# A change to a kernel

A Trainium2 kernel in raw Bass. Each change is traced through the code before it is run; then its result is given, and at the end why.

## The inputs

From the reference program:

~~~python
D_MODEL = 2048
BATCH = 1
SEQ = 256
DEPTH = 1
N_MIXERS = 4
HEAD_DIM = 128
N_HEADS = D_MODEL // HEAD_DIM
Q_BLOCK = 128
EPS = 1e-6
FOX_FGATE_BIAS = 2.0
MLA_Q_RANK = 512
MLA_KV_RANK = 512
MLA_NOPE = 128
MLA_ROPE = 64
MLA_V = 128
ROPE_THETA = 10000.0
SGU_CHUNK = 128
SGU_WIDTH = D_MODEL
SGU_GROUP_DIM = 128
SGU_GROUPS = SGU_WIDTH // SGU_GROUP_DIM
D_FF = 5632
CONV_WIDTH = 3
CHUNK = 64
HG_HEADS = 8
HG_DK = 128
HG_DV = 128
HG_WIDTH = HG_HEADS * HG_DV
AT_HEADS = 16
AT_DH = 64
AT_WIDTH = AT_HEADS * AT_DH
LEFT_CHUNKS = 8
BAND = (LEFT_CHUNKS + 1) * CHUNK
REL_CLIP = 256
N_REL = 2 * REL_CLIP + 1
D_FF_2 = 4 * D_MODEL
N_BRANCH = 2
D_IN = 4 * HG_WIDTH + 3 * AT_WIDTH + N_BRANCH * D_MODEL
SPLIT_POINTS = (HG_WIDTH, 2 * HG_WIDTH, 3 * HG_WIDTH, 4 * HG_WIDTH,
                4 * HG_WIDTH + AT_WIDTH, 4 * HG_WIDTH + 2 * AT_WIDTH, 4 * HG_WIDTH + 3 * AT_WIDTH)
_drawn_inputs = setup_inputs
def setup_inputs(seed=0):
    out = dict(first_inputs(seed))
    for name, value in second_inputs(seed + 1).items():
        if name != "x":
            out[name + "_2"] = value
    return out
def setup_inputs(seed=0):
    import zlib
    import numpy as np
    out = dict(_drawn_inputs(seed))
    spreads = {}
    factors = {'ffn_conv_b': 7.111,
     'hg_norm_w_2': 25.502,
     'rel_bias_2': 24.554,
     'norm_mix_w_2': 6.469,
     'norm_mlp_w_2': 16.437,
     'norm_final_w_2': 7.393}
    for name, (base, spread) in spreads.items():
        noise = np.random.default_rng([zlib.crc32(name.encode()), seed]).standard_normal(out[name].shape)
        drawn = base * np.exp(spread * noise) if base else spread * noise
        out[name] = __import__('jax').numpy.asarray(drawn.astype(out[name].dtype))
    for name, factor in factors.items():
        out[name] = (out[name] * factor).astype(out[name].dtype)
    return out
~~~

## The kernel

This version passes the check below. Parts that the changes do not touch are left out, as marked.

~~~python
from contextlib import ExitStack
import numpy as np
import concourse.bass as bass
from concourse import mybir
ALU = mybir.AluOpType
ACT = mybir.ActivationFunctionType
AX_X, AX_XY = mybir.AxisListType.X, mybir.AxisListType.XY
F32 = mybir.dt.float32
F32R = mybir.dt.float32r
U8 = mybir.dt.uint8
P = 128
T = 256
TT = T // P
D = 2048
KT = D // P
# ... lines 16 to 18 left out
JT = CW // P
RING = 4
AHEAD = RING - 1
SLOT_K = 2
SPC = KT // SLOT_K
NCH = D // CW
FOX_H = 16
GROUPS = FOX_H // JT
# ... lines 27 to 38 left out
G_MIX, G_FFN, G_MIX2, G_MLP2, G_FQ, G_FK, G_LB, G_END = 0, 16, 32, 48, 64, 65, 66, 82
# ... lines 40 to 68 left out
def build_program(nc, a, out):
    with ExitStack() as ctx:
# ... lines 71 to 77 left out
        A_hi, A_lo = sb("A_hi", [P, KT, T], F32R), sb("A_lo", [P, KT, T], F32R)
        B_hi, B_lo = sb("B_hi", [P, KT, T], F32R), sb("B_lo", [P, KT, T], F32R)
# ... lines 80 to 132 left out
        turned, turn_act, turn_dve = sem("turned"), sem("turn_act"), sem("turn_dve")
# ... lines 134 to 146 left out
        half_block, half_sent, half_back, half_scaled = (
            sem("half_block"), sem("half_sent"), sem("half_back"), sem("half_scaled"))
# ... lines 149 to 151 left out
        mixed_hi, mixed_lo = sem("mixed_hi"), sem("mixed_lo")
# ... lines 153 to 173 left out
        R7 = R6 + rounds(NCH * SPC)
        B7 = rounds(SPC + NCH * JT // SLOT_K)
        R_END = R7 + FFN2 * B7
        F1 = rounds(3 * SPC)
        U1 = rounds(2 * SPC)
        U2 = rounds(SPC)
        TN_X, TN_RES1, TN_VALUE, TN_DOWN1 = 0, 4, 8, 9
        TN_HG = TN_DOWN1 + 4
        TN_MERGE, TN_RES2, TN_FFN2 = TN_HG + 6, TN_HG + 10, TN_HG + 14
# ... lines 183 to 192 stand in the diff
                  + [4 * HG_W + k * AT_W + CW for k in range(3)] + GATE_COL[3:])
        HG_AT = [18, 54]
        AT_AT = [93, 137]
        def hg_step(p):
            for g, b in enumerate(HG_AT):
                if p == b:
                    return g, "turn_q", 0
                if p == b + 2:
                    return g, "turn_f", 0
# ... lines 202 to 208 left out
        def at_steps(p):
            steps = []
            for g, b in enumerate(AT_AT):
                for j in range(8):
                    for kind, at in (("mix", 2 * j + 5), ("turn_p", 2 * j + 3), ("score", 2 * j + 1)):
                        if p == b + at:
                            steps.append((kind, g, j))
                for j in range(0, 8, 2):
                    if p == b + 2 * j - 1:
# ... lines 218 to 224 stand in the diff
                    if p == begun[j] + after[kind]]
        stage_q, stage_k = unit(0), unit(1)
        v_sb, sq_sb = unit(2), unit(3)
        qT, kT = unit(4)[:, 0:T], unit(4)[:, T:2 * T]
        cum = unit(5)[0:FOX_H, 0:T]
        logf = unit(5)[:, 2 * T:2 * T + TT * FOX_H].rearrange("p (t c) -> p t c", t=TT)
        until = unit(5)[:, 3 * T:4 * T]
        fw_raw = unit(6)[:, 0:256]
        f_lin = unit(6)[0:2 * FOX_H, 320:320 + T]
        f_logit, f_abs = unit(6)[:, 256:288], unit(6)[:, 288:320]
        fw = C_hi[:, 0:2, :].rearrange("p j t -> p (j t)").rearrange("p (k n) -> p k n", k=KT)
        fw_hi, fw_lo = fw[:, :, 0:FOX_H], fw[:, :, FOX_H:2 * FOX_H]
        gates = scratch[:, 9:15, :].rearrange("p u c -> p (u c)").rearrange("p (h b c) -> p h b c", h=FOX_H, b=3)
        level_rows = unit(7)
        qk_rows = nc.dram_tensor("qk_rows", (2, P, 1024), F32, kind="Internal").ap()
        fox_x, fox_q, fox_k = unit(6), unit(8), unit(5)
        at_x, at_q, at_k = (unit(1), unit(0)), unit(13), unit(14)
        cum_rows = nc.dram_tensor("cum_rows", (FOX_H, 3, P), F32, kind="Internal").ap()
# ... lines 243 to 247 left out
        up_rows = nc.dram_tensor("up_rows", (P, 1024), F32, kind="Internal").ap()
        v_pad = scratch[:, 2:4, :].rearrange("p t (h d) -> p t h d", d=P)
        biased = scratch[:, 4:6, :].rearrange("p u c -> p (u c)").rearrange("p (h t) -> p h t", t=T)
        rel_rows = scratch[:, 11:13, :].rearrange("p u c -> p (u c)").rearrange("p (h t) -> p h t", t=T)
        q2T, k2T = unit(6)[:, 0:T], unit(6)[:, T:3 * T].rearrange("p (u t) -> p u t", u=2)
        h_q, h_k, run, rest = unit(4), unit(5), unit(6), unit(7)
        h_v, h_g = unit(8), unit(9)
        Z = [unit(10), unit(11)]
        near, far = unit(12), unit(13)[:, 0:CW]
# ... lines 257 to 262 stand in the diff
            return u.rearrange("p (b j t q) -> p t j b q", b=4, j=JT, t=TT)[:, t]
        def of_quads(u, j):
            return u.rearrange("p (a j t q) -> p j t a q", a=4, j=JT, t=TT)[:, j]
        def block_columns(u, t):
            return u.rearrange("p (b j t q) -> p t b j q", b=4, j=JT, t=TT)[:, t]
        def tokens(u):
            return u.rearrange("p (t a q) -> p t a q", t=TT, a=4)
        def from_quads(u):
            return u.rearrange("p (a m q) -> p m a q", a=4, m=JT * TT)
# ... lines 272 to 274 left out
        def _(sp):
# ... lines 276 to 304 left out
            for p, (c, k) in enumerate(OUT1):
# ... lines 306 to 352 left out
        def _(pe):
            def gemm(R, p, hi, lo, kp, banks, first, last, late=None, half=None):
                pe.wait_ge(w_lo_ready, RING * R + p + 1)
                ring = p % RING
                for t in range(TT):
                    if late and t == 1:
                        pe.wait_ge(*late)
                    for kk in range(SLOT_K):
# ... lines 361 to 365 left out
                        m = pe.matmul(o, lo[:, kt, ts], wh, start=False, stop=last and kk == SLOT_K - 1)
# ... lines 367 to 369 left out
            def turn(src, n):
                pe.wait_ge(turn_act, n)
                pe.wait_ge(turn_dve, n)
                for j in range(JT):
                    for t in range(TT):
                        m = pe.transpose(turn_ps[:, j * T + t * P:j * T + (t + 1) * P], src(t, j), ident)
                m.then_inc(turned, 1)
            def halves(u):
                return lambda t, j: u[:, t * CW + j * P:t * CW + (j + 1) * P]
            def chunk_of_resid(c):
                return lambda t, j: resid[:, t, c * CW + j * P:c * CW + (j + 1) * P]
            def turn_pair(j0, done):
                for j in (j0, j0 + 1):
                    for t in range(TT):
                        m = pe.transpose(acc[:, 4 + j, t * P:(t + 1) * P], chunk_of_resid(0)(t, j), ident)
# ... lines 385 to 391 left out
            def gemm_first():
                for kk in range(SLOT_K):
# ... lines 394 to 396 left out
                    for t in range(TT):
                        pe.matmul(acc[:, BK[0][t], :], A_hi[:, kk, t * P:(t + 1) * P], wh, start=kk == 0, stop=False)
                    pe.wait_ge((w0_lo, w_lo_ready)[kk], 1)
                    for t in range(TT):
                        pe.matmul(acc[:, BK[0][t], :], A_hi[:, kk, t * P:(t + 1) * P], wl, start=False, stop=False)
                    pe.wait_ge(early_lo, kk + 1)
                    for t in range(TT):
                        m = pe.matmul(acc[:, BK[0][t], :], A_lo[:, kk, t * P:(t + 1) * P], wh, start=False, stop=False)
# ... lines 405 to 411 left out
            def first_steps(p):
# ... lines 413 to 415 left out
                if p == 1:
                    pe.wait_ge(turn_dve, TN_X + 1)
                if p in (1, 2, 3):
                    pe.wait_ge(x_in[p], 16)
                    turn(chunk_of_resid(p), TN_X + p)
                if p in (2, 4):
                    pe.wait_ge(turn_dve, TN_X + 1 + p // 2)
                if p == 4:
                    turn_tabs()
                if p == 6:
                    pe.wait_ge(turn_dve, NCH)
                if p == 9:
                    pe.wait_ge(f_lo, 1)
                    pe.wait_ge(tabs_kept, 1)
                    o = acc[0:2 * FOX_H, 6, 0:T]
                    for kt in range(KT):
                        pe.matmul(o, fw[:, kt, :], A_hi[:, kt, :], start=kt == 0, stop=False)
                        m = pe.matmul(o, fw[:, kt, :], A_lo[:, kt, :], start=False, stop=kt == KT - 1)
                    m.then_inc(f_turned, 1)
                if p == 11:
                    pe.wait_ge(f_kept, 1)
                    for t in range(TT):
                        m = pe.transpose(acc[:, 6, T + 2 * t * FOX_H:T + 2 * (t + 1) * FOX_H],
                                         f_lin[:, t * P:(t + 1) * P], ident[0:2 * FOX_H, 0:2 * FOX_H])
# ... lines 440 to 442 left out
            def cumulate():
                pe.wait_ge(log_f, 1)
                pe.wait_ge(late_in, 16)
                pe.matmul(acc[0:FOX_H, 7, 0:T], logf[:, 0, :], until, start=True, stop=False)
                pe.matmul(acc[0:FOX_H, 7, P:T], logf[:, 1, :], until[:, 0:P], start=False, stop=True).then_inc(cum_turned, 1)
# ... lines 448 to 459 left out
            def fox_step(kind, g, j):
# ... lines 461 to 466 left out
                if kind == "mix":
                    pe.wait_ge(probs_kept, n + 1)
                    pe.wait_ge(mixed_lo, n)
                    pe.wait_ge(z1_out, 3 * g + 3)
                    v = halves(v_sb)
                    pe.matmul(acc[:, 5, 0:T], v(0, j), pT[:, 0:T], start=True, stop=False)
                    pe.matmul(acc[:, 5, P:T], v(1, j), pT[:, T:T + P], start=False, stop=True).then_inc(mixed, 1)
            def fox_pass(R, g, first=False):
                for p in range(3 * SPC):
# ... lines 476 to 490 left out
                    gemm(R, p, A_hi, A_lo, s, BK[c % 2], s == 0, s == SPC - 1, late, z1_half if s == SPC - 1 else None)
# ... lines 492 to 495 left out
            for p, (c, k) in enumerate(OUT1):
                for kind, j in fox_steps(p, last=True):
                    fox_step(kind, GROUPS - 1, j)
                late = None
                if k == 0:
                    if c == 0:
                        pe.wait_ge(z1_first, 3 * GROUPS)
                        late = z1_out, 3 * GROUPS
                    elif c > 1:
# ... lines 505 to 512 stand in the diff
                    c, s = divmod(p, SPC)
# ... lines 514 to 525 stand in the diff
            def downs(R, p0, banks, free, ready, steps=None, operand=(C_hi, C_lo)):
                for q in range(2 * NCH):
                    n, s = divmod(q, 2)
                    if steps:
                        steps(q)
                    if q == 0:
                        pe.wait_ge(*ready)
                    if s == 0 and free[n]:
                        pe.wait_ge(*free[n])
# ... lines 535 to 539 left out
            def last_value(q):
                if q == 2:
                    pe.wait_ge(up1_out, 2 * FFN1)
                    turn(halves(up_q), TN_VALUE)
            def down1_steps(q):
                if q >= 3 and q % 2 == 1:
                    m = (q - 3) // 2
                    pe.wait_ge(down1_out, 4 * (FFN1 - 1) + m + 1)
                    turn(chunk_of_resid(m), TN_DOWN1 + m)
# ... lines 549 to 551 left out
            downs(R4 - 2, 0, D1_LAST, [None, (down1_out, 4 * (FFN1 - 1) - 1), (down1_out, 4 * (FFN1 - 1) + 1), (down1_out, 4 * (FFN1 - 1))], (gated, FFN1),
                  down1_steps, (B_hi, B_lo))
            def level(g, k):
# ... lines 555 to 559 left out
                elif k == 0:
                    pe.wait_ge(turn_dve, TN_HG + 3 * g + 2)
# ... lines 562 to 575 left out
            def hg_mix(g):
                pe.wait_ge(lv_kept, (LEVELS + 1) * (g + 1))
                pe.wait_ge(z2_out, 4 * g + 3)
                v = halves(h_v)
# ... lines 580 to 587 left out
            def at_step(kind, g, j):
                n = FOX_H + 8 * g + j
                pair = FOX_H + 4 * g + j // 2
                if kind == "score":
                    if n == FOX_H:
                        pe.wait_ge(turn_dve, TN_HG + 6)
# ... lines 594 to 598 left out
                if kind == "mix":
                    pe.wait_ge(probs_kept, n + 1)
                    pe.wait_ge(z2_out, 8 + 6 * g + 3)
                    if j % 2 == 0:
                        pe.wait_ge(mixed_lo, pair)
# ... lines 604 to 611 left out
            for p in range(Z2 * SPC):
                c, s = divmod(p, SPC)
                if p == 1:
                    pe.wait_ge(down1_out, 4 * FFN1)
                    turn(chunk_of_resid(3), TN_DOWN1 + 3)
                step = hg_step(p)
                if step:
                    g, kind, k = step
                    if kind in ("turn_q", "turn_f"):
                        f = kind == "turn_f"
                        pe.wait_ge(z2_out, 4 * g + 1 + f)
                        turn(halves(stage_k if f else stage_q), TN_HG + 3 * g + f)
# ... lines 624 to 627 left out
                    if kind == "turn_y":
                        pe.wait_ge(hg_normed, g + 1)
                        turn(halves(Z[0]), TN_HG + 3 * g + 2)
# ... lines 631 to 634 left out
                if p in (0, 2, 4, 6):
                    pe.wait_ge(turn_dve, TN_DOWN1 + p // 2 + 1)
                if s == 0 and c >= 2:
                    pe.wait_ge(z2_out, c - 1)
                gemm(R4, p, A_hi, A_lo, s, BK[c % 2], s == 0, s == SPC - 1)
            H = SPC // 2
            for p in range(NCH * SPC):
                n, s = divmod(p, SPC)
                if p == 0:
                    pe.wait_ge(z2_out, Z2 - 1)
                    pe.wait_ge(turn_dve, TN_HG + 6)
                if p == H:
                    pe.wait_ge(z2_out, Z2)
                    pe.wait_ge(mixed_lo, FOX_H + AT_H // 2)
                if s % H == 0 and n:
                    pe.wait_ge(merge_read, 2 * n - 1 + s // H)
                gemm(R5, p, B_hi, B_lo, s, BK[s // H], s % H == 0, s % H == H - 1)
            for p in range(NCH * SPC):
# ... lines 653 to 663 stand in the diff
                    else:
                        pe.wait_ge(res2_out, n - 1)
                gemm(R6, p, A_hi, A_lo, s, BK[n % 2], s == 0, s == SPC - 1)
            def ups2(R, i, first=False):
                for p in range(SPC):
# ... lines 669 to 680 stand in the diff
            ups2(R7, 0, first=True)
            def downs2(R, p0, i, operand, banks=D2_BANKS):
                downs(R, p0, banks, [None, None, None, (down2_out, 4 * i - 3)], (up2_lo, i), None, operand)
            ups2(R7 + U2, 1)
            downs2(R7 + U2, SPC, 1, (C_hi, C_lo))
            pe.wait_ge(down2_out, 3)
            with pe.Fori(2, FFN2) as i:
                R = R7 + U2 + B7 * (i - 1)
                ups2(R, i)
                downs2(R, SPC, i, (C_hi, C_lo))
                pe.wait_ge(down2_out, 4 * i - 1)
            def last_downs():
                H = NCH
                pe.wait_ge(up2_lo, FFN2)
                for q in range(H):
                    gemm(R_END - 2, q, A_hi, A_lo, q % 2, D2_LAST[q // 2], q % 2 == 0, q % 2 == 1)
                pe.wait_ge(down2_out, 4 * FFN2 - 3)
                for t in range(TT):
                    for q in range(H, 2 * NCH):
# ... lines 700 to 702 left out
                        for kk in range(SLOT_K):
                            wh, wl = (w[:, q % RING, kk * CW:(kk + 1) * CW] for w in (w_hi, w_lo))
                            kt, last = q % 2 * SLOT_K + kk, q % 2 == 1 and kk == SLOT_K - 1
                            pe.matmul(o, A_hi[:, kt, ts], wh, start=q % 2 == 0 and kk == 0, stop=False)
                            pe.matmul(o, A_hi[:, kt, ts], wl, start=False, stop=False)
                            m = pe.matmul(o, A_lo[:, kt, ts], wh, start=False, stop=last)
# ... lines 709 to 712 left out
        def _(act):
# ... lines 714 to 750 left out
            def operand_back(n, src, hi, kt, g=None):
                nth = BY_BLOCK.index(n)
                act.wait_ge(half_back, 64 * (nth + 1))
                if g is not None:
                    for j in range(JT):
                        v = src.rearrange("p (a j e) -> p j a e", a=4, j=JT)[:, j]
                        m = act.activation(v, v, ACT.Copy, scale=gain[:, g + kt + j:g + kt + j + 1])
                    chain.link(m)
                act.activation(in_tokens(hi[:, kt:kt + JT, :]), from_quads(src), ACT.Copy).then_inc(turn_act, 1)
# ... lines 760 to 770 left out
            def keep_mix(n, nth, dst):
# ... lines 772 to 777 left out
            def early_operand(j):
                return act.activation(A_hi[:, j, :], acc[:, 4 + j, 0:T], ACT.Copy,
# ... lines 780 to 796 left out
            operand(TN_X + 1, A_hi, JT, G_MIX)
# ... lines 798 to 803 left out
            def first_steps(p):
                if p in (0, 1):
                    operand(TN_X + 2 + p, A_hi, (2 + p) * JT, G_MIX)
# ... lines 807 to 810 left out
                if p == 2:
                    act.dma_start(f_bias, a["b_f"].partition_broadcast(P)).then_inc(f_in, 16)
                    act.dma_start(fw_raw.rearrange("p (k n) -> p k n", k=KT),
                                  a["w1"][:, 3 * D:3 * D + FOX_H].rearrange("(k p) n -> p k n", p=P)).then_inc(f_in, 16)
# ... lines 815 to 823 left out
                if p == 9:
                    act.wait_ge(f_turned, 1)
                    act.activation(f_lin, acc[0:2 * FOX_H, 6, 0:T], ACT.Copy).then_inc(f_kept, 1)
# ... lines 827 to 848 left out
            def fox_step(kind, g, j):
# ... lines 850 to 860 left out
                if kind == "mix":
                    keep_mix(n, n, B_hi[:, bass.ds(n, 1), :])
            def fox_pass(R, g, first=False):
                for p in range(3 * SPC):
# ... lines 865 to 873 left out
                    if s == SPC - 1:
                        if not first:
                            act.wait_ge(*((mixed, JT * g) if c == 2 else (qk_block, 2 * g - 1 + c)))
                        evacuate((stage_q, stage_k, v_sb)[c], BK[c % 2], rstd, RING * R + p + 1, z1_out,
# ... lines 878 to 880 left out
            fox_pass(R1 + F1, 1)
            with act.Fori(2, GROUPS) as g:
                fox_pass(R1 + F1 * g, g)
            for p in range(NCH * SPC):
                split(R2, p)
                for kind, j in fox_steps(p, last=True):
                    fox_step(kind, GROUPS - 1, j)
                for m in range(NCH - 1):
# ... lines 889 to 895 stand in the diff
                if not first:
                    act.wait_ge(conv_dve, n)
                act.activation(up_f.rearrange("p (m a q) -> p m a q", m=JT * TT, a=4), from_quads(up_t),
                               ACT.Copy).then_inc(up1_flat, 1)
            def conv_tap(i, half, src, dst, done):
                for j in range(JT):
                    col = JT * i + j + half * (D_FF // P)
                    m = act.activation(dst[:, j * T:(j + 1) * T], src[:, j * T:(j + 1) * T], ACT.Identity,
# ... lines 904 to 923 left out
                        act.wait_ge(gated, i)
                    conv_tap(i, 1, up_f, u_T, conv_act)
                if k == 5:
                    act.wait_ge(slot_done, RING * R)
                    gated_value(i)
            def gated_value(i, hi=C_hi):
                act.wait_ge(product, i + 1)
                act.activation(hi[:, 0:JT, :].rearrange("p k t -> p (k t)"), u_T, ACT.Copy).then_inc(gated_hi, 1)
# ... lines 932 to 937 stand in the diff
                        act.wait_ge(rstd_ready, 2)
                    if at and 1 <= p <= 6:
                        gate_step(p - 1, 0)
                    if not first and at <= p <= at + 5:
                        value_step(p - at, i - 1, R)
                    if last and p >= 2 * SPC - 2:
                        gate_step(p - 2 * SPC + 2, i)
                    if p % SPC == SPC - 1:
# ... lines 946 to 948 left out
                        if last and c:
# ... lines 950 to 967 left out
            ups1(R4 - 2 - B3, FFN1 - 1, last=True)
            for q in range(2 * NCH):
# ... lines 970 to 975 left out
                if q == 5:
                    gated_value(FFN1 - 1, B_hi)
            for q in range(2 * NCH):
                split(R4 - 2, q)
                if q >= 3 and q % 2 == 1:
                    m = (q - 3) // 2
                    operand(TN_DOWN1 + m, A_hi, m * JT, G_MIX2)
                    square(2, m)
            def keep_z2(c):
                after = RING * R4 + SPC * (c + 1)
                banks = BK[c % 2]
                if c < 8:
# ... lines 988 to 996 left out
                    evacuate((stage_q, stage_k, h_v, h_g)[k], banks, rstd, after, z2_out)
                    if k == 3:
                        act.wait_ge(turn_dve, TN_HG + 3 * g + 2)
                        act.wait_ge(z2_out, c + 1)
                        act.activation(unit(14), h_g, ACT.Sigmoid).then_inc(hg_sig, 1)
                elif 8 <= c < 11 or 14 <= c < 17:
# ... lines 1003 to 1005 left out
                    if k < 2:
                        act.wait_ge(*((qk_block, 2 * GROUPS + 1 + k) if g else (turned, on_pe(TN_HG + 5))))
                        evacuate((stage_q, stage_k)[k], banks, rstd, after, z2_out, blocks=True)
                    else:
                        act.wait_ge(slot_done, after)
                        act.wait_ge(*((mixed, FOX_H + 8) if g else (zeroed, 1)))
# ... lines 1012 to 1017 left out
                else:
# ... lines 1019 to 1023 left out
                    if c == 21:
                        act.wait_ge(masked, FOX_H + AT_H)
                    evacuate(unit(GATE_U[c - 11 if c < 14 else c - 14]), banks, rstd, after, z2_out)
            def at_step(kind, g, j):
                n = FOX_H + 8 * g + j
                pair = FOX_H + 4 * g + j // 2
# ... lines 1030 to 1042 left out
                if kind == "mix" and j % 2 == 1:
                    keep_mix(n, pair, B_hi[:, pair - 8:pair - 7, :])
            for p in range(Z2 * SPC):
                split(R4, p)
                if p == 1:
                    operand(TN_DOWN1 + 3, A_hi, 3 * JT, G_MIX2)
# ... lines 1049 to 1051 left out
                if step:
                    g, kind, k = step
                    if kind in ("turn_q", "turn_f"):
                        f = kind == "turn_f"
                        act.wait_ge(turned, on_pe(TN_HG + 3 * g + f + 1))
                        act.wait_ge(turn_dve, TN_HG + 3 * g + f)
# ... lines 1058 to 1062 left out
                        act.wait_ge(hg_mixed, g + 1)
                        act.wait_ge(hg_gated, g + 1)
                        act.activation(unit(14), pair3, ACT.Square, scale=P ** -0.5).then_inc(hg_square, 1)
                    if kind == "turn_y":
                        operand(TN_HG + 3 * g + 2, B_hi, g * JT)
                for kind, g, j in at_steps(p):
                    at_step(kind, g, j)
                if p % SPC == SPC - 1:
                    keep_z2(p // SPC)
# ... lines 1072 to 1078 stand in the diff
                    for k in range(2):
                        u = unit(GATE_U[n + NCH * k])
                        m = act.activation(u, u, ACT.Sigmoid)
                    m.then_inc(gate2_sig, 1)
# ... lines 1083 to 1094 stand in the diff
                act.activation(in_tokens(hi[:, 0:JT, :]), from_quads(block_t), ACT.Copy).then_inc(up2_hi, 1)
# ... lines 1096 to 1101 stand in the diff
                        act.wait_ge(rstd_ready, 4)
                    if not first and p == at:
                        act.wait_ge(slot_done, RING * R)
                        up2_operand(i - 1, C_hi)
                if not first:
                    act.wait_ge(up2_block, i)
                act.wait_ge(slot_done, RING * R + SPC)
                for t in range(TT):
                    m = act.activation(by_block(block_q, t), acc[:, BK[3 if first else 0][t], :].rearrange("p (j b q) -> p j b q", j=JT, b=4),
# ... lines 1111 to 1122 left out
            for q in range(2 * NCH):
                split(R_END - 4, q)
                if q == 6:
                    up2_operand(FFN2 - 1, A_hi)
# ... lines 1127 to 1154 left out
        def _(dve):
# ... lines 1156 to 1162 left out
            def operand(n, hi, lo, kt, g=None):
# ... lines 1164 to 1172 left out
                m.then_inc(turn_dve, 1)
            def operand_back(n, src, hi, lo, kt):
                dve.wait_ge(turn_act, n + 1)
                dve.tensor_tensor(in_tokens(lo[:, kt:kt + JT, :]), from_quads(src), f32(in_tokens(hi[:, kt:kt + JT, :])),
                                  ALU.subtract).then_inc(turn_dve, 1)
            def half_blocks(n, x, src, ready):
                nth = BY_BLOCK.index(n)
                dve.wait_ge(*ready)
                if nth:
                    dve.wait_ge(half_sent, 16 * nth)
# ... lines 1183 to 1185 left out
            def chunk_of_resid(c):
                return lambda t: resid[:, t, c * CW:(c + 1) * CW]
# ... lines 1188 to 1214 left out
            def keep_mix(nth, hi, lo):
                dve.wait_ge(mixed_hi, nth + 1)
                dve.tensor_tensor(lo, acc[:, 5, 0:T].unsqueeze(1), f32(hi), ALU.subtract).then_inc(mixed_lo, 1)
            def early_operand(j):
                dve.wait_ge(*((early_hi, j + 1) if j < 3 else (turn_act, 1)))
                return dve.scalar_tensor_tensor(
                    out=A_lo[:, j, :], in0=acc[:, 4 + j, 0:T], scalar=gain[:, G_MIX + j:G_MIX + j + 1],
                    in1=f32(A_hi[:, j, :]), op0=ALU.mult, op1=ALU.subtract)
# ... lines 1223 to 1231 left out
            early_operand(3).then_inc(turn_dve, 1)
            split(0, 1 - AHEAD)
            split(0, 2 - AHEAD)
            operand(TN_X + 1, A_hi, A_lo, JT, G_MIX)
            def first_steps(p):
                if p in (0, 1):
                    operand(TN_X + 2 + p, A_hi, A_lo, (2 + p) * JT, G_MIX)
# ... lines 1239 to 1256 left out
                if p == 11:
# ... lines 1258 to 1260 left out
                    for half in range(2):
                        for t in range(TT):
                            v = f_logit[:, t * FOX_H:(t + 1) * FOX_H]
                            col = T + (2 * t + half) * FOX_H
                            m = dve.scalar_tensor_tensor(out=v, in0=acc[:, 6, col:col + FOX_H], scalar=rstd[:, t:t + 1],
# ... lines 1266 to 1274 left out
                if p == 2 * SPC:
                    dve.wait_ge(const_in, 16)
                    dve.wait_ge(cum_turned, 1)
                    dve.tensor_copy(cum, acc[0:FOX_H, 7, 0:T]).then_inc(cum_kept, 1)
            def blocked_heads(u):
                return u.rearrange("p (b m q) -> p b m q", b=4, m=2 * JT)
            def head_squares(u, nth):
                dve.wait_ge(z1_out, nth)
# ... lines 1283 to 1286 left out
            def head_norm(u, nth):
                dve.wait_ge(head_rstd, nth)
# ... lines 1289 to 1291 left out
            def qk_blocks(x, u, nth):
# ... lines 1293 to 1298 left out
            def fox_step(kind, g, j):
# ... lines 1300 to 1302 left out
                if kind == "mix":
                    keep_mix(n, B_hi[:, bass.ds(n, 1), :], B_lo[:, bass.ds(n, 1), :])
            def fox_pass(R, g, first=False):
                for p in range(3 * SPC):
# ... lines 1307 to 1317 left out
                    if p == SPC + 3:
                        head_squares(stage_q, 3 * g + 1)
                    if p == SPC + 5:
                        head_norm(stage_q, 2 * g + 1)
# ... lines 1322 to 1324 left out
                        qk_blocks(fox_x, stage_q, 2 * g + 1)
# ... lines 1326 to 1329 left out
                        dve.wait_ge(head_normed, 2 * g + 2)
                        dve.wait_ge(qk_sent, 32 * g + 16)
                        qk_blocks(fox_x, stage_k, 2 * g + 2)
            fox_pass(R1, 0, first=True)
            fox_pass(R1 + F1, 1)
            for g in range(2, GROUPS):
                fox_pass(R1 + F1 * g, g)
            for p in range(NCH * SPC):
                split(R2, p)
# ... lines 1339 to 1347 stand in the diff
                        add_chunk(m, BK[m % 2], RING * R2 + p + 1, res1_out)
            def turn_blocks(n, first=False):
                dve.wait_ge(up1_out, n + 1)
                if not first:
                    dve.wait_ge(up1_sent, 16 * n)
                dve.transpose(up_x, up_q).then_inc(up1_block, 1)
            def conv_taps(i, half, d, src, dst):
                for j in range(JT):
                    col = JT * i + j + half * (D_FF // P)
# ... lines 1357 to 1377 left out
                    dve.wait_ge(conv_dve, 2 * i + 2)
                    dve.tensor_tensor(u_T, u_T, g_T, ALU.mult).then_inc(product, 1)
                if k == 5:
                    gated_low(i, C_hi, C_lo)
            def gated_low(i, hi, lo):
                dve.wait_ge(gated_hi, i + 1)
                dve.tensor_tensor(flat(lo[:, 0:JT, :]), u_T, f32(flat(hi[:, 0:JT, :])), ALU.subtract).then_inc(gated, 1)
            def ups1(R, i, first=False, at=0, last=False):
                for p in range(2 * SPC):
# ... lines 1387 to 1392 stand in the diff
                    if at and 1 <= p <= 6:
                        gate_step(p - 1, 0)
                    if not first and at <= p <= at + 5:
                        value_step(p - at, i - 1)
                    if p == SPC:
                        turn_blocks(2 * i, first)
                if first:
                    turn_blocks(1)
            def downs(R, p0, banks, done, ahead=True, steps=None, turn=None):
                for q in range(2 * NCH):
                    if ahead or q + AHEAD < 2 * NCH:
                        split(R, p0 + q)
                    if turn is not None and q == 0:
                        turn_blocks(turn)
# ... lines 1407 to 1411 left out
            def last_steps(q):
                gate_step(q + 3, FFN1 - 1)
                if q == 3:
                    dve.wait_ge(turn_act, TN_VALUE + 1)
                    chain.link(conv_taps(FFN1 - 1, 1, 1, turn_ps, u_T))
                    conv_taps(FFN1 - 1, 1, 2, turn_ps, u_T).then_inc(turn_dve, 1)
                if q == 4:
                    dve.wait_ge(turn_dve, TN_VALUE + 1)
                    dve.tensor_tensor(u_T, u_T, g_T, ALU.mult).then_inc(product, 1)
                if q == 5:
                    gated_low(FFN1 - 1, B_hi, B_lo)
            ups1(R3 + U1, 1, at=7)
            downs(R3 + U1, 2 * SPC, D1_BANKS, down1_out, steps=lambda q: gate_step(q - 1, 1), turn=3)
            with dve.Fori(2, FFN1 - 1) as i:
# ... lines 1426 to 1428 left out
                downs(R, 2 * SPC, D1_BANKS, down1_out, steps=lambda q: gate_step(q - 1, i), turn=2 * i + 1)
                chain.leave(FFN1 - 3)
            ups1(R4 - 2 - B3, FFN1 - 1, last=True)
            downs(R4 - 4, 0, D1_TURN, down1_out, steps=last_steps)
            def down1_steps(q):
                if q >= 3 and q % 2 == 1:
                    m = (q - 3) // 2
                    operand(TN_DOWN1 + m, A_hi, A_lo, m * JT, G_MIX2)
# ... lines 1437 to 1466 left out
            for p in range(Z2 * SPC):
                split(R4, p)
                if p == 1:
                    operand(TN_DOWN1 + 3, A_hi, A_lo, 3 * JT, G_MIX2)
# ... lines 1471 to 1475 left out
                if step:
                    g, kind, k = step
                    if kind == "turn_q":
# ... lines 1479 to 1481 left out
                        dve.scalar_tensor_tensor(out=h_q, in0=turn_ps, scalar=float(P) ** -0.5, in1=unit(14),
                                                 op0=ALU.mult, op1=ALU.mult).then_inc(turn_dve, 1)
                    if kind == "turn_f":
# ... lines 1485 to 1491 left out
                        dve.tensor_scalar(h_k, run, -1.0, 1.0, ALU.mult, ALU.add).then_inc(turn_dve, 1)
# ... lines 1493 to 1502 left out
                for g, b in enumerate(HG_AT):
# ... lines 1504 to 1509 left out
                    if p == b + 34:
                        operand(TN_HG + 3 * g + 2, B_hi, B_lo, g * JT)
# ... lines 1512 to 1524 left out
                for g, c in enumerate((8, 14)):
                    for k in range(2):
                        if p == SPC * (c + k + 1) + 1:
                            nth = 2 * (GROUPS + g) + k
                            dve.wait_ge(z2_out, c + k + 1)
                            qk_blocks(at_x[k], (stage_q, stage_k)[k], nth + 1)
                for kind, g, j in at_steps(p):
                    if kind == "score":
                        mask_scores(FOX_H + 8 * g + j, j % 2, lambda t: biased[:, j, (1 - t) * P:2 * P])
                    if kind == "mix" and j % 2 == 1:
                        k = 8 + 4 * g + j // 2
                        keep_mix(8 + k, B_hi[:, k:k + 1, :], B_lo[:, k:k + 1, :])
            H = SPC // 2
            for p in range(NCH * SPC):
                split(R5, p)
# ... lines 1540 to 1546 stand in the diff
                    dve.wait_ge(gate2_sig, n + 1)
                    dve.wait_ge(slot_done, RING * R5 + p + 1)
                    if k == 0 and n:
                        dve.wait_ge(half_block, BY_BLOCK.index(TN_MERGE + n - 1) + 1)
                    g3 = unit(GATE_U[n + NCH * k]).rearrange("p (t c) -> p t c", t=TT)
                    dve.tensor_tensor((stage_q, stage_k)[k].rearrange("p (t c) -> p t c", t=TT), g3,
                                      acc[:, 2 * k:2 * k + 2, :], ALU.mult).then_inc(merge_read, 1)
                    if k == 1:
                        dve.wait_ge(merge_read, 2 * n + 2)
                        dve.tensor_tensor(stage_q, stage_q, stage_k, ALU.add).then_inc(merged_out, 1)
# ... lines 1557 to 1567 stand in the diff
            def up2_operand(i, hi, lo):
                dve.wait_ge(up2_hi, i + 1)
                dve.tensor_tensor(in_tokens(lo[:, 0:JT, :]), from_quads(block_t), f32(in_tokens(hi[:, 0:JT, :])),
                                  ALU.subtract).then_inc(up2_lo, 1)
# ... lines 1572 to 1577 stand in the diff
                    if not first and p == at:
                        up2_operand(i - 1, C_hi, C_lo)
                dve.wait_ge(up2_out, i + 1)
                dve.tensor_tensor(block_q, block_q, block_q, ALU.mult).then_inc(up2_squared, 1)
                dve.wait_ge(up2_squared, i + 1)
                dve.wait_ge(*((half_sent, 16 * len(BY_BLOCK)) if first else (up2_sent, 16 * i)))
                dve.transpose(block_x, block_q).then_inc(up2_block, 1)
            ups2(R7, 0, first=True)
            ups2(R7 + U2, 1, at=6)
# ... lines 1587 to 1592 left out
            downs(R_END - 4, 0, D2_BANKS, down2_out,
                  steps=lambda q: q == 6 and up2_operand(FFN2 - 1, A_hi, A_lo))
# ... lines 1595 to 1634 left out
        def _(pool):
# ... lines 1636 to 1647 left out
            def head_norm(nth):
                pool.wait_ge(head_sums, nth + 1)
                if nth:
                    pool.wait_ge(head_normed, nth)
                inverse_root(head_rs, head_ss, 2 * JT, head_rstd)
            qk_by_quad = qk_rows.rearrange("k (a p) (b e) -> k b p a e", a=4, b=4)
            def send_blocks(nth, x):
                pool.wait_ge(qk_block, nth + 1)
                if nth > 1:
                    pool.wait_ge(qk_back, 64 * (nth - 1))
                pool.dma_start(qk_rows[nth % 2], x).then_inc(qk_sent, 16)
            def bring_blocks(nth, kept, dst):
                pool.wait_ge(qk_sent, 16 * (nth + 1))
                if kept:
                    pool.wait_ge(qk_kept, kept)
                for b in range(4):
                    pool.dma_start(dst[32 * b:32 * (b + 1), :].rearrange("p (a e) -> p a e", a=4),
                                   qk_by_quad[nth % 2, b]).then_inc(qk_back, 16)
            norm(0)
            for g in range(GROUPS):
                for k in range(2):
                    head_norm(2 * g + k)
                    send_blocks(2 * g + k, fox_x)
                    if g == 0 and k == 1:
                        pool.wait_ge(level_in, 16)
                        pool.tensor_copy(levels[:, :, :].rearrange("p l t -> p (l t)"), level_rows).then_inc(levels_made, 1)
# ... lines 1674 to 1691 stand in the diff
            pool.wait_ge(masked, FOX_H)
            pool.memset(near, 0.0).then_inc(filled, 1)
            up_by_quad = up_rows.rearrange("(a p) (b e) -> b p a e", a=4, b=4)
            for n in range(2 * FFN1 - 1):
                pool.wait_ge(up1_block, n + 1)
                if n:
                    pool.wait_ge(up1_back, 64 * n)
                pool.dma_start(up_rows, up_x).then_inc(up1_sent, 16)
                pool.wait_ge(up1_sent, 16 * (n + 1))
# ... lines 1701 to 1728 left out
            load_bias(1)
            for k in range(2):
                send_blocks(2 * GROUPS + 2 + k, at_x[k])
                bring_blocks(2 * GROUPS + 2 + k, FOX_H + AT_H // 4, (at_q, at_k)[k])
            for n in range(NCH - 1):
                half_trip(TN_MERGE + n, block_x, block_t,
                          (turn_dve, TN_MERGE + n) if n else (mixed, FOX_H + AT_H))
            pool.wait_ge(merged_out, NCH)
            pool.dma_start(gain_out, a["gain_out"].partition_broadcast(P)).then_inc(gain_in, 16)
# ... lines 1738 to 1744 stand in the diff
                    pool.wait_ge(up2_back, 64 * i)
                else:
                    pool.wait_ge(half_back, 64 * len(BY_BLOCK))
                pool.dma_start(turn_rows, block_x).then_inc(up2_sent, 16)
                pool.wait_ge(up2_sent, 16 * (i + 1))
                pool.wait_ge(*((up2_lo, i) if i else (turn_dve, TN_RES2 + 3)))
                for b in range(4):
                    pool.dma_start(block_t[32 * b:32 * (b + 1), :].rearrange("p (a e) -> p a e", a=4),
                                   rows_by_quad[b]).then_inc(up2_back, 16)
# ... lines 1754 to 1756 left out
def kernel(**inputs):
# ... lines 1758 to 1778 left out
    for name, v in arrays.items():
        v = np.ascontiguousarray(v)
        fed[f"in_{name}"] = v
        aps[name] = nc.dram_tensor(f"in_{name}", v.shape, mybir.dt.from_np(v.dtype), kind="ExternalInput").ap()
    out = nc.dram_tensor("out_h", (1, T, D), F32, kind="ExternalOutput").ap()
# ... lines 1784 to 1786 left out
~~~

## The check

Each version is built for the chip and then run in the instruction-level simulator with its race detector on. The run must end, and the outputs must be finite and agree with the reference within bounds. A version can fail by a data race, a semaphore race, a deadlock, NaN or inf, wrong values, a read of memory that it has not written, or a refusal by the build. The simulator fills memory that was never written with NaN and refuses most reads of bytes that still belong to an earlier tile.

## Change 1, to the kernel above

~~~diff
--- before.py
+++ after.py
@@ -183,10 +183,10 @@
         BY_BLOCK = [TN_RES1 + m for m in range(3)] + [TN_MERGE + n for n in range(3)] + [TN_RES2 + n for n in range(3)]
         def on_pe(n):
             return n - sum(m < n for m in BY_BLOCK)
-        OUT1 = ([(0, k) for k in range(6)] + [(1, k) for k in range(6)] + [(0, 6), (0, 7), (1, 6), (1, 7)]
+        OUT1 = ([(0, k) for k in range(6)] + [(1, k) for k in range(6)] + [(0, 6), (1, 6), (0, 7), (1, 7)]
                 + [(c, k) for c in (2, 3) for k in range(8)])
-        OUT1_END = [14, 16, 24, 32]
-        RES1_AT = [20, 23, 30]
+        OUT1_END = [15, 16, 24, 32]
+        RES1_X, RES1_AT = [15, 18, 24], [21, 25]
         GATE_COL = [4 * HG_W + 3 * AT_W + k * CW for k in range(8)]
         Z2_COL = ([k * HG_W + g * CW for g in range(2) for k in range(4)]
                   + [4 * HG_W + k * AT_W for k in range(3)] + GATE_COL[:3]
@@ -218,7 +218,7 @@
                         steps.append(("turn_qk", g, j))
             return steps
         def fox_steps(p, last=False):
-            begun = (2, 4, 5, 7) if last else (3, 5, 7, 9)
+            begun = (2, 4, 6, 8) if last else (3, 5, 7, 9)
             after = {"mix": 4, "turn_p": 2, "score": 0, "turn_qk": -1} if last else \
                     {"mix": 5, "turn_p": 2, "score": 0, "turn_qk": -2}
             return [(kind, j) for kind in ("mix", "turn_p", "score", "turn_qk") for j in range(JT)
@@ -257,6 +257,7 @@
         GATE_U = [8, 9, 10, 11, 12, 13, 14, 4]
         block_q, block_x, block_t = unit(0), unit(2), unit(3)
         turn_rows = nc.dram_tensor("turn_rows", (P, 1024), F32, kind="Internal").ap()
+        half_rows = nc.dram_tensor("half_rows", (P, 1024), F32, kind="Internal").ap()
         res1_x, res1_t = unit(6), (unit(5), unit(8), unit(5))
         gain_out = scratch[:, 4:6, :].rearrange("p u c -> p (u c)")
         def by_block(u, t):
@@ -505,8 +506,8 @@
                         pe.wait_ge(res1_out, c - 1)
                 if p == 0:
                     pe.wait_ge(mixed_lo, FOX_H - JT)
-                if p == 12:
-                    pe.wait_ge(mixed_lo, FOX_H)
+                if p in (12, 14):
+                    pe.wait_ge(mixed_lo, FOX_H - (14 - p))
                 gemm(R2, p, B_hi, B_lo, k, BK[c % 2], k == 0, k == SPC - 1, late)
             def ups1(R, i, first=False):
                 for p in range(2 * SPC):
@@ -514,12 +515,11 @@
                     if first:
                         if p == 0:
                             pe.wait_ge(res1_out, 3)
-                            pe.wait_ge(turn_dve, TN_RES1 + 3)
                         if p == 2:
                             pe.wait_ge(res1_out, 4)
-                            turn(chunk_of_resid(3), TN_RES1 + 3)
-                        if p == 6:
-                            pe.wait_ge(turn_dve, TN_RES1 + 4)
+                            turn(chunk_of_resid(3), TN_RES1)
+                        if p in (0, 2, 4, 6):
+                            pe.wait_ge(turn_dve, TN_RES1 + p // 2 + 1)
                     elif p % SPC == 0:
                         pe.wait_ge(up1_out, 2 * i - 1 + p // SPC)
                     gemm(R, p, A_hi, A_lo, s, BK[c], s == 0, s == SPC - 1)
@@ -653,11 +653,9 @@
                 n, s = divmod(p, SPC)
                 if p == 2:
                     pe.wait_ge(merged_out, NCH)
-                    turn(halves(stage_q), TN_MERGE + NCH - 1)
-                if p == 0:
-                    pe.wait_ge(turn_dve, TN_MERGE + 3)
-                if p == 6:
-                    pe.wait_ge(turn_dve, TN_MERGE + 4)
+                    turn(halves(stage_q), TN_MERGE)
+                if p in (0, 2, 4, 6):
+                    pe.wait_ge(turn_dve, TN_MERGE + p // 2 + 1)
                 if s == 0:
                     if n < 2:
                         pe.wait_ge(merge_read, 2 * NCH - 1 + n)
@@ -669,12 +667,11 @@
                     if first:
                         if p == 0:
                             pe.wait_ge(res2_out, 3)
-                            pe.wait_ge(turn_dve, TN_RES2 + 3)
                         if p == 2:
                             pe.wait_ge(res2_out, 4)
-                            turn(chunk_of_resid(3), TN_RES2 + 3)
-                        if p == 6:
-                            pe.wait_ge(turn_dve, TN_RES2 + 4)
+                            turn(chunk_of_resid(3), TN_RES2)
+                        if p in (0, 2, 4, 6):
+                            pe.wait_ge(turn_dve, TN_RES2 + p // 2 + 1)
                     elif p == 0 and not isinstance(i, int):
                         pe.wait_ge(up2_out, i)
                     gemm(R, p, B_hi, B_lo, p, BK[3 if first else 0], p == 0, p == SPC - 1)
@@ -889,7 +886,7 @@
                     if p == OUT1_END[m] + 2:
                         act.wait_ge(res1_out, m + 1)
                         square(1, m)
-                    if p == RES1_AT[m]:
+                    if m < 2 and p == RES1_AT[m]:
                         operand_back(TN_RES1 + m, res1_t[m], A_hi, m * JT, G_FFN)
             def flatten(n, first=False):
                 act.wait_ge(up1_back, 64 * (n + 1))
@@ -932,6 +929,8 @@
             def ups1(R, i, first=False, at=0, last=False):
                 for p in range(2 * SPC):
                     split(R, p)
+                    if first and p == 1:
+                        operand_back(TN_RES1 + 2, res1_t[2], A_hi, 2 * JT, G_FFN)
                     if first and p == 2:
                         operand(TN_RES1 + 3, A_hi, 3 * JT, G_FFN)
                         square(1, 3)
@@ -1072,7 +1071,7 @@
             for p in range(NCH * SPC):
                 split(R5, p)
                 n, s = divmod(p, SPC)
-                if n and s == 6:
+                if n in (1, 2) and s == 7:
                     operand_back(TN_MERGE + n - 1, block_t, A_hi, (n - 1) * JT)
                 if s == 0:
                     act.wait_ge(z2_out, Z2)
@@ -1083,12 +1082,14 @@
             for p in range(NCH * SPC):
                 split(R6, p)
                 n, s = divmod(p, SPC)
+                if p == 1:
+                    operand_back(TN_MERGE + 2, block_t, A_hi, 2 * JT)
                 if p == 2:
                     operand(TN_MERGE + NCH - 1, A_hi, (NCH - 1) * JT)
                 if p == 2 + SPC * n and n:
                     act.wait_ge(res2_out, n)
                     square(3, n - 1)
-                if n and s == 6:
+                if n in (1, 2) and s == 7:
                     operand_back(TN_RES2 + n - 1, block_t, B_hi, (n - 1) * JT, G_MLP2)
             def up2_operand(i, hi):
                 act.wait_ge(up2_back, 64 * (i + 1))
@@ -1096,6 +1097,8 @@
             def ups2(R, i, first=False, at=2):
                 for p in range(SPC):
                     split(R, p)
+                    if first and p == 1:
+                        operand_back(TN_RES2 + 2, block_t, B_hi, 2 * JT, G_MLP2)
                     if first and p == 2:
                         operand(TN_RES2 + 3, B_hi, 3 * JT, G_MLP2)
                         square(3, 3)
@@ -1339,9 +1342,9 @@
                 for kind, j in fox_steps(p, last=True):
                     fox_step(kind, GROUPS - 1, j)
                 for m in range(NCH - 1):
-                    if p == OUT1_END[m]:
+                    if p == RES1_X[m]:
                         half_blocks(TN_RES1 + m, res1_x, chunk_of_resid(m), (res1_out, m + 1))
-                    if p == RES1_AT[m]:
+                    if m < 2 and p == RES1_AT[m]:
                         operand_back(TN_RES1 + m, res1_t[m], A_hi, A_lo, m * JT)
                 for m in range(NCH):
                     if p == OUT1_END[m] - 1:
@@ -1387,6 +1390,8 @@
                     split(R, p)
                     if last and p == 2 * SPC - 1:
                         gate_step(2, i)
+                    if first and p == 1:
+                        operand_back(TN_RES1 + 2, res1_t[2], A_hi, A_lo, 2 * JT)
                     if first and p == 2:
                         operand(TN_RES1 + 3, A_hi, A_lo, 3 * JT, G_FFN)
                         sum_squares(1)
@@ -1540,7 +1545,7 @@
                 n, s = divmod(p, SPC)
                 if n and s == 0:
                     half_blocks(TN_MERGE + n - 1, block_x, lambda t: stage_q[:, t * CW:(t + 1) * CW], (merged_out, n))
-                if n and s == 6:
+                if n in (1, 2) and s == 7:
                     operand_back(TN_MERGE + n - 1, block_t, A_hi, A_lo, (n - 1) * JT)
                 if s % H == H - 1:
                     k = s // H
@@ -1557,11 +1562,13 @@
             for p in range(NCH * SPC):
                 split(R6, p)
                 n, s = divmod(p, SPC)
+                if p == 1:
+                    operand_back(TN_MERGE + 2, block_t, A_hi, A_lo, 2 * JT)
                 if p == 2:
                     operand(TN_MERGE + NCH - 1, A_hi, A_lo, (NCH - 1) * JT)
                 if n and s == 0:
                     half_blocks(TN_RES2 + n - 1, block_x, chunk_of_resid(n - 1), (res2_out, n))
-                if n and s == 6:
+                if n in (1, 2) and s == 7:
                     operand_back(TN_RES2 + n - 1, block_t, B_hi, B_lo, (n - 1) * JT)
                 if s == SPC - 1:
                     add_chunk(n, BK[n % 2], RING * R6 + p + 1, res2_out)
@@ -1572,6 +1579,8 @@
             def ups2(R, i, first=False, at=2):
                 for p in range(SPC):
                     split(R, p)
+                    if first and p == 1:
+                        operand_back(TN_RES2 + 2, block_t, B_hi, B_lo, 2 * JT)
                     if first and p == 2:
                         operand(TN_RES2 + 3, B_hi, B_lo, 3 * JT, G_MLP2)
                         sum_squares(3)
@@ -1674,18 +1683,18 @@
                     if g == 0 and k == 1:
                         pool.wait_ge(cum_out, 32)
                     bring_blocks(2 * g + k, JT * g, (fox_q, fox_k)[k])
-            half_by_quad = turn_rows.rearrange("(a p) (b e) -> b p a e", a=4, b=4)
+            rows_by_quad, half_by_quad = (r.rearrange("(a p) (b e) -> b p a e", a=4, b=4) for r in (turn_rows, half_rows))
             def half_trip(n, x, dst, free):
                 nth = BY_BLOCK.index(n)
                 pool.wait_ge(half_block, nth + 1)
-                if nth:
-                    pool.wait_ge(half_back, 64 * nth)
-                pool.dma_start(turn_rows, x).then_inc(half_sent, 16)
+                if nth > 1:
+                    pool.wait_ge(half_back, 64 * (nth - 1))
+                pool.dma_start((half_rows, turn_rows)[nth % 2], x).then_inc(half_sent, 16)
                 pool.wait_ge(half_sent, 16 * (nth + 1))
                 pool.wait_ge(*free)
                 for b in range(4):
                     pool.dma_start(dst[32 * b:32 * (b + 1), :].rearrange("p (a e) -> p a e", a=4),
-                                   half_by_quad[b]).then_inc(half_back, 16)
+                                   (half_by_quad, rows_by_quad)[nth % 2][b]).then_inc(half_back, 16)
             for m in range(NCH - 1):
                 half_trip(TN_RES1 + m, res1_x, res1_t[m], (turn_dve, TN_RES1 + m - 1) if m == 2 else (qk_kept, FOX_H))
             norm(1)
@@ -1738,7 +1747,6 @@
             for n in range(NCH - 1):
                 half_trip(TN_RES2 + n, block_x, block_t, (turn_dve, TN_RES2 + n - 1 if n else TN_MERGE + 3))
             norm(3)
-            rows_by_quad = half_by_quad
             for i in range(FFN2):
                 pool.wait_ge(up2_block, i + 1)
                 if i:
~~~

### Trace

1. The diff, hunk by hunk.
   - `OUT1` reorders p=13 and p=14. `OUT1_END` becomes [15,16,24,32], `RES1_X` [15,18,24] is new, and `RES1_AT` becomes [21,25].
   - `begun` for the last fox group becomes (2,4,6,8).
   - `half_rows` is a new DRAM tensor of (128,1024) fp32.
   - PE `OUT1` waits `mixed_lo` at p=12 and p=14.
   - PE `ups1`, R6 and `ups2` turn chunk 3 under the base index and wait `turn_dve` at p=0,2,4,6.
   - ACT and DVE move the third `operand_back` of RES1, MERGE and RES2 to p==1 of the next phase, and the first two of MERGE and RES2 from s==6 to s==7.
   - DVE starts RES1 half blocks at `RES1_X`.
   - Pool `half_trip` alternates `half_rows`/`turn_rows` and waits `half_back` only when nth>1, for 64*(nth-1). `rows_by_quad` is defined earlier.

2. `OUT1` order. The list gives p=12 (0,6), p=13 (1,6), p=14 (0,7), p=15 (1,7). Chunk 0 ends at p=14 and `OUT1_END[0]-1` is 14; chunk 1 ends at 15. `add_chunk` waits slot count p+1, so 15 and 16, both correct. Chunk 2 starts at p=16 on `BK[0]` and waits `res1_out` 1, given by the add at p=14. SP walks the same list.

3. Are the heads ready? k=6 covers kt 12 and 13, needing `mixed_lo` 14; `FOX_H - (14 - 12)` is 14. k=7 needs 16, and p=14 asks for 16. The last group's mixes stand at begun+4: 6, 8, 10, 12. Mix 3 at p=12 comes before the wait of 16 at p=14, so no cycle. In each step the mix precedes the next `turn_p`, then the score, now evenly spaced by two.

4. PE `ups1`. The indices are TN_RES1=4, TN_VALUE=8. `turn(chunk_of_resid(3), TN_RES1)` waits both turn semaphores at 4, meaning the four TN_X operands are finished; RES1 0 to 2 do not go through `turn_ps`. The number of PE turns is unchanged, so `on_pe(8)` = 8-3 = 5 still names this one. The gemm waits 5, 6, 7, 8 at p=0,2,4,6, for kt 0-1, 4-5, 8-9, 12-13: exactly the chunks in order. DVE increments in the order back 0, back 1, back 2 (p==1), operand 3 (p==2).

5. Could that hang? ACT and DVE reach p==1 after a split that refills the ring; PE p=0 needs only back 0, and p=2 needs back 1, both earlier in program order. Back 2 is needed at p=4. The pool sends trip 2 after DVE p=24 of R2. No cycle appears in the printed waits.

6. MERGE. TN_MERGE=19, TN_RES2=23. The turn waits 19 and `merged_out` 4; `on_pe(23)` is 23-6=17, matching 4+1+1+4+6+1 PE turns. R6 waits 20, 21, 22, 23 at p=0,2,4,6. DVE runs back 0 at p=15, half block 1 at p=16, back 1 at p=23, half block 2 at p=24, back 2 at R6 p=1. Trip n's return also waits `turn_dve` 19+n, which implies back n-1 has consumed `block_t`. These trips stay serial.

7. RES2. Trip 0 waits 22, reached at R6 p=1. Trip 1's printed wait is only `TN_RES2 + n - 1` = 23, which is before back 0 gives 24. Does trip 1 overwrite `block_t` early? Its `half_block` comes from DVE p=16, behind back 0's DVE instruction at p=15, which itself follows ACT's `turn_act`. VectorE's queue is strict FIFO, and the later transpose waits for `res2_out` 2, given by the add at p=15 behind back 0, so here it starts only after the preceding operations in this chain. Trip 2 likewise follows back 1 at p=23. The up2 trip waits `(turn_dve, TN_RES2 + 3)` and all nine returns, which closes `block_t` and `turn_rows`.

8. The new DRAM rows. nth=0 writes `half_rows` and reads `half_by_quad`; nth=1 writes `turn_rows` and reads `rows_by_quad`. The tuple order agrees on both sides. Each send is followed by `half_sent` 16*(nth+1) before the reads, so no unwritten row is read, and `half_sent` has one send outstanding at a time.

9. Now the returns of RES1, with the removed wait. Before, trip 1 waited `half_back` 64 before its send. Now nth=1 waits only `half_block` 2, `half_sent` 32 and `qk_kept` FOX_H. Does anything else order trip 1's four return DMAs after trip 0's completion? `half_block` 2 comes from DVE p=18: `half_blocks` waits `res1_out` 2 and `half_sent` 16. DVE's first wait that depends on `half_back` is `operand_back(0)` at p=21, three steps later. ACT's matching wait is also p=21. Nothing printed orders them.

10. Values at that point: trip 0 contributes 4*16=64, trip 1 another 64, both to `half_back`. ACT's `act.wait_ge(half_back, 64 * (nth + 1))` with nth=0 wants 64 and means all of `unit(5)` is filled. With both trips in flight, for example 60 from trip 0 and 4 from trip 1 also make 64. Does one Pool queue save it? The Trainium skill, on why a DMA increments its semaphore by 16, says that in-flight DMAs sharing a semaphore can fill each other's count, and asks for one semaphore per in-flight slot. Nothing orders DMA completions across the 16 engines.

11. The next pair repeats it. Trip 2's `half_block` is DVE p=24, its free wait is `turn_dve` 5 (back 0), and its own new wait is `half_back` 64. Back 1 is at p=25. So trip 2's returns may be in flight while ACT waits 128 for trip 1. Even the pool's 64, which protects `half_rows`, can be reached by trip 1's increments.

12. Does the similar `qk_back` scheme show that this is accepted? `send_blocks(2)` waits 64 with returns 0 and 1 possibly outstanding, but it first needs `qk_block` 3, issued by DVE in pass 1 after scores of group 0 at p=3, which use those returned blocks. `bring_blocks(2)` waits `qk_kept` JT. That scheme has ordering that RES1 lacks; its hidden consumer waits are left out. So the two cases differ.

13. Weighing. Order, counts, turns, MERGE, RES2 and the DRAM views hold. The open fault is RES1: a wait for `half_back` 64 (then 128) that two trips' increments can meet. In time, trip 1 starts about three steps later, so values probably come out right; the stale data in `unit(5)` is a consequence of the same fault. The forecast is that the detector reports a semaphore race on `half_back` first; the doubt is whether it treats DMAs of one queue as completing in order.

Verdict before the run: it fails with a semaphore race (chance of passing: 35 in 100).

### Result

The version passed the check. It also gave the right result on a Trainium2 chip.

## Why change 1 passed

A near version failed with a data race:

~~~text
RaceCondition: Single-core race (core 0)
WRITE(A_hi) without proper synchronization with prior op READ(A_hi) which is DVE instruction #1389, but this WRITE is only synchronized with DVE instructions through #1386.
Prior Instruction I-13283 : DVE TensorTensor wait:S[turn_act]>=22 out=[dt.float32r@A_lo_set+2048:[[4096, 128], [1, 1024]]] in=[dt.float32@scratch_set+3072:[[15360, 128], [32, 8], [256, 4], [1, 32]], dt.float32@A_hi_set+2048:[[4096, 128], [1, 1024]]] op=AluOpType.subtract  update:S[turn_dve]++1
[cut]
~~~

From that version to this one:

~~~diff
--- before.py
+++ after.py
@@ -1072,5 +1072,5 @@
                 split(R5, p)
                 n, s = divmod(p, SPC)
-                if n and s == 7:
+                if n in (1, 2) and s == 7:
                     operand_back(TN_MERGE + n - 1, block_t, A_hi, (n - 1) * JT)
                 if s == 0:
@@ -1090,5 +1090,5 @@
                     act.wait_ge(res2_out, n)
                     square(3, n - 1)
-                if n and s == 7:
+                if n in (1, 2) and s == 7:
                     operand_back(TN_RES2 + n - 1, block_t, B_hi, (n - 1) * JT, G_MLP2)
             def up2_operand(i, hi):
@@ -1546,5 +1546,5 @@
                 if n and s == 0:
                     half_blocks(TN_MERGE + n - 1, block_x, lambda t: stage_q[:, t * CW:(t + 1) * CW], (merged_out, n))
-                if n and s == 7:
+                if n in (1, 2) and s == 7:
                     operand_back(TN_MERGE + n - 1, block_t, A_hi, A_lo, (n - 1) * JT)
                 if s % H == H - 1:
@@ -1569,5 +1569,5 @@
                 if n and s == 0:
                     half_blocks(TN_RES2 + n - 1, block_x, chunk_of_resid(n - 1), (res2_out, n))
-                if n and s == 7:
+                if n in (1, 2) and s == 7:
                     operand_back(TN_RES2 + n - 1, block_t, B_hi, B_lo, (n - 1) * JT)
                 if s == SPC - 1:
~~~

The easiest place to break was the third MERGE chunk. Its `operand_back(TN_MERGE + 2, block_t, A_hi, 2 * JT)` moved to `p == 1` of R6, so the old call in R5 at n=3 must go. `if n in (1, 2) and s == 7:` removes it on both ACT and DVE.

The near version kept `if n and s == 7:`. There the chunk was handled at R5 p=31 and again at R6 p=1. The message names a DVE read of this call: `turn_act` >= 22, which both passes wait for, is n+1 for 21 = TN_MERGE + 2, and the A_hi offset 2048 is 8 tiles of 256. The unordered A_hi write is likely ACT's second call, and the read then the first DVE pass. Its only printed wait, `half_back` >= 64*6 = 384, was already met and does not order it after the DVE read.

The shared `half_back` count also holds. Trip 1 issues its returns only after `pool.wait_ge(half_sent, 16 * (nth + 1))`. The Trainium skill, on DMA, says that all 16 engines post the increment on a Pool-issued DMA, and that an increment lands only after that engine's earlier writes, across its queues. A full count for send 1 therefore means that trip 0's returns have landed. That the detector accepts the pair for this reason is likely, not shown.

The trace in hindsight. Step 9 went wrong: "Nothing printed orders them." Step 8 had quoted the `half_sent` wait but treated it only as protection for the rows. Step 10 stopped at the shared-semaphore warning and "Nothing orders DMA completions across the 16 engines". It did not ask what a later full count on the same engines proves.

In `half_trip` the send stands after the previous trip's returns, and the new returns stand behind that send's full count. By the skill's strongly ordered increment, 60 from trip 0 plus 4 from trip 1 cannot occur.

Step 11 fails likewise: `half_sent` 48 covers trip 1's returns before trip 2's are issued, and the pool's 64 cannot be met by trip 1's increments in place of trip 0's. This suspected second fault is therefore absent from the passing version. Step 12's "That scheme has ordering that RES1 lacks" does not make RES1 a fault either: `bring_blocks` waits for its send's full `qk_sent` before its returns just as `half_trip` waits for `half_sent`, and trip 2's `half_block` at DVE p=24 follows back 0 at p=21. The open fault of step 13 falls with these.

Step 6 listed the right MERGE order, with the third call only at R6 p=1. It never asked what excluded p=31, the place where the near version broke.

To carry over. When a call moves out of a loop into the next phase, check that the old loop condition excludes that trip on every engine. When Pool-issued DMAs share a semaphore, check whether a full wait on a later DMA from the same queue stands between them before calling the count ambiguous.
